# A change to a kernel

A Trainium2 kernel in raw Bass. Each change is traced through the code before it is run; then its result is given, and at the end why.

## The inputs

From the reference program:

~~~python
D_MODEL = 1024
BATCH = 1
SEQ = 512
DEPTH = 1
HEAD_DIM = 64
ATT_WIDTH = D_MODEL // 2
RWKV_WIDTH = D_MODEL - ATT_WIDTH
ATT_HEADS = ATT_WIDTH // HEAD_DIM
RWKV_HEADS = RWKV_WIDTH // HEAD_DIM
MIX_WIDTH = ATT_WIDTH + RWKV_WIDTH
DILATED_PATTERNS = ((128, 1), (512, 4), (2048, 16))
DECAY_LORA = 64
AAA_LORA = 64
GATE_LORA = 128
SHIFT_WIDTH = 3 * RWKV_WIDTH + DECAY_LORA + AAA_LORA + GATE_LORA
IN_WIDTH = 3 * ATT_WIDTH + SHIFT_WIDTH
PEER_N_KEYS = 128
PEER_N_EXPERTS = PEER_N_KEYS * PEER_N_KEYS
PEER_HEADS = 8
PEER_KEY_DIM = 256
PEER_TOPK = 16
PEER_TOKEN_BLOCK = 128
NORM_EPS = 1e-6
LNX_EPS = 64e-5
MASK_VALUE = -1e30
RET_W = 3 * D_MODEL // 8
RET_HEADS = RET_W // HEAD_DIM
HGRN_W = 3 * D_MODEL // 8
HGRN_HEADS = HGRN_W // HEAD_DIM
HGRN_DK = HEAD_DIM
GLA_W = D_MODEL // 4
GLA_HEADS = GLA_W // HEAD_DIM
GLA_DK = HEAD_DIM // 2
GLA_QK = GLA_HEADS * GLA_DK
GLA_GATE_RANK = 16
GLA_TAU = 16.0
D_MIX = RET_W + HGRN_W + GLA_W
CHUNK = 64
ROPE_BASE = 10000.0
def setup_inputs(seed=0):
    out = dict(first_inputs(seed))
    for name, value in second_inputs(seed + 1).items():
        if name != "x":
            out[name + "_2"] = value
    return out
def setup_inputs(seed=0):
    import zlib
    import numpy as np
    out = dict(_drawn_inputs(seed))
    spreads = {}
    factors = {'norm1_g': 4.017,
     'q_norm_g': 8.0,
     'k_norm_g': 8.0,
     'w_decay_up': 6.894,
     'k_k': 3.93,
     'k_a': 3.237,
     'lnx_g': 8.0,
     'lnx_b': 8.0,
     'norm2_g': 8.0,
     'peer_w_query': 3.061,
     'peer_sub_keys1': 3.006,
     'peer_sub_keys2': 3.229,
     'peer_u': 3.38,
     'peer_v': 3.004,
     'norm_mix_2': 5.812,
     'norm_ffn_2': 6.405,
     'ret_norm_2': 8.0,
     'hgrn_norm_2': 8.0,
     'gla_ba_2': 8.0,
     'gla_norm_2': 8.0,
     'router_group_b_2': 8.0,
     'router_expert_b_2': 34.868,
     'norm_final_2': 8.861}
    for name, (base, spread) in spreads.items():
        noise = np.random.default_rng([zlib.crc32(name.encode()), seed]).standard_normal(out[name].shape)
        drawn = base * np.exp(spread * noise) if base else spread * noise
        out[name] = jnp.asarray(drawn.astype(out[name].dtype))
    for name, factor in factors.items():
        out[name] = (out[name] * factor).astype(out[name].dtype)
    return out
~~~

## The kernel

This version passes the check below. Parts that the changes do not touch are left out, as marked.

~~~python
from contextlib import ExitStack
import math
import numpy as np
import concourse.bass as bass
from concourse import mybir
ALU = mybir.AluOpType
ACT = mybir.ActivationFunctionType
AX = mybir.AxisListType
F32 = mybir.dt.float32
F32R = mybir.dt.float32r
I32 = mybir.dt.int32
U32 = mybir.dt.uint32
P = 128
S = 512
TT = S // P
D = 1024
KD = D // P
HD = 64
NEG_LOG_DECAY = math.exp(-0.5)
N_KEYS, PEER_HEADS, TOPK = 128, 8, 16
HK = PEER_HEADS * TOPK
N_EXPERTS, N_GROUPS, PER_GROUP, D_EXPERT = 32, 4, 8, 256
NR = N_GROUPS + N_EXPERTS
MOE_T = 64
MOE_EXTRA = 16
MOE_PAIRS = (N_EXPERTS + MOE_EXTRA) // 2
MOE_PLAIN = N_EXPERTS - MOE_EXTRA
# ... lines 28 to 45 left out
RC = 64
RLEVELS = [2, 4, 8, 16, 32]
MIX_LEVELS = [1, 2, 4, 8, 16, 32]
def constant_tables():
# ... lines 50 to 73 left out
    bias = np.stack([logs - slope * masked for slope in slopes])
# ... lines 75 to 100 left out
class Core:
    def __init__(self, nc, dram, ctx):
        self.nc, self.dram, self.ctx = nc, dram, ctx
        self.names = {}
        self.retired, self.cleared = [], []
        self.bank = [ctx.enter_context(nc.psum_tensor(f"bank{i}", [P, S], F32)) for i in range(8)]
    def sb(self, name, shape, dt=F32, ctx=None, side=None):
        n = self.names[name] = self.names.get(name, 0) + 1
        name = name if n == 1 else f"{name}_{n}"
        return (ctx or self.ctx).enter_context(self.nc.sbuf_tensor(name, shape, dt, side=side))
    def sems(self, ctx, *names):
        held = ExitStack()
        found = []
        for name in names:
            n = self.names[name] = self.names.get(name, 0) + 1
            found.append(held.enter_context(self.nc.semaphore(name if n == 1 else f"{name}_{n}")))
        ctx.callback(self.retire, found, held)
        return found if len(found) > 1 else found[0]
# ... lines 119 to 135 left out
        at = VEC_AT[name][0]
# ... lines 137 to 152 left out
        self.core, self.items, self.issued = core, items, 0
# ... lines 154 to 171 left out
def repeat(ap, n):
    return ap.unsqueeze(2).to_broadcast([ap.shape[0], ap.shape[1], n])
def tiled(ap, n):
    return ap.unsqueeze(1).to_broadcast([ap.shape[0], n, ap.shape[1]])
def allocate(core):
    nc = core.nc
    core.x = core.sb("x", [P, KD, S])
    core.vec = core.sb("vec", [P, NVEC])
    core.ident = core.sb("ident", [P, P])
    core.ones = core.sb("ones", [P, P])
    core.headones = core.sb("headones", [P, P])
    core.mod = core.sb("mod", [P, 12 * KD])
    core.gain = core.sb("gain", [P, 4 * KD])
    core.root = core.sb("root", [P, S])
    core.h_rows = nc.dram_tensor("h_rows_kept", (S, D), F32, kind="Internal").ap()
    core.x_kept = nc.dram_tensor("x_kept", (P, KD * S), F32, kind="Internal").ap()
    core.cond_kept = nc.dram_tensor("cond_kept", (1, D), F32, kind="Internal").ap()
    core.answered = nc.dram_tensor("answered", (2 * S, D), F32, kind="Internal").ap()
# ... lines 190 to 198 left out
class Modulation:
    FIRST, NEEDED, QUARTERS = 28, 16, 64
    def __init__(self, core, st):
        self.core, self.at, self.conds = core, {}, [None, core.sb("cond_2", [P, D], ctx=st)[:, :]]
        self.dotted, self.added = core.sems(st, "mod_dotted", "mod_added")
        self.parts_added, self.next = 0, 0
    def lend(self, st, first, last, slots):
        loaded = [self.core.sems(st, f"mod_loaded{i}") for i in range(len(slots))]
        for n in range(first, last):
            i, turn = (n - first) % len(slots), (n - first) // len(slots)
# ... lines 209 to 230 left out
        core = self.core
        dve.wait_ge(self.dotted, hi)
        at = VEC_AT["ada_b"][0]
# ... lines 234 to 246 left out
        self.core, self.made = core, 0
        flat_x = core.x[:, :, :].rearrange("p k t -> p (k t)")
        self.x, self.rows, self.cond = flat_x, [flat_x[:, i * D:i * D + D] for i in range(self.PLACES)], flat_x[:, self.PLACES * D:(self.PLACES + 1) * D]
        self.kept, self.back, self.cond_loaded, self.dotted, self.added = core.sems(st, "x_kept", "x_back", "cond_loaded", "later_dotted", "later_added")
# ... lines 251 to 287 left out
        core, lo, hi = self.core, self.FIRST, self.LAST
        at = VEC_AT["ada_b"][0]
# ... lines 290 to 294 left out
def stage_first(core, zr, qk, v, h, m, bias, bias_loaded):
    nc, ring, x, bank = core.nc, core.ring, core.x, core.bank
# ... lines 297 to 310 left out
    gain, shift, rms = core.gain[:, 0:8], core.mod[:, 0:8], core.root
    with ExitStack() as st:
# ... lines 313 to 325 left out
        in_loaded, c_loaded, c2_loaded, c_squashed, squared, summed, logged, inverted, scaled, shifted = core.sems(
# ... lines 327 to 330 left out
        stay_ready, gains_ready, copied, stayed, left, emptied = core.sems(
# ... lines 332 to 334 left out
        with nc.Block() as block:
# ... lines 336 to 376 left out
            def _(pe):
# ... lines 378 to 382 left out
                for c, (i, k) in enumerate(CHUNKS):
# ... lines 384 to 394 left out
                    for f in range(tiles):
                        mine = slice(f * P, f * P + P)
# ... lines 397 to 482 left out
                def scale(k):
                    dve.scalar_tensor_tensor(out=h[:, k, :], in0=x[:, k, :], scalar=gain[:, k:k + 1], in1=rms[:, :],
                                             op0=ALU.mult, op1=ALU.mult).then_inc(scaled, 1)
# ... lines 486 to 563 left out
def stage_project(core, first, plan, rhs, only_dve=False, norm=None, root=None, router=None, ahead=None, later=None, rest=None):
# ... lines 565 to 572 left out
    with ExitStack() as st:
        r_hi, r_lo = [core.sb(n, [P, KD, S], F32R, ctx=st) for n in ("rhs_hi", "rhs_lo")]
        w_hi, w_lo = [core.sb(n, [P, CH, S], F32R, ctx=st) for n in ("w_hi", "w_lo")]
        r_upper, r_split, w_upper, w_split, chunk_used, act_emptied, dve_emptied = core.sems(
            st, "r_upper", "r_split", "w_upper", "w_split", "chunk_used", "act_emptied", "dve_emptied")
        low_summed, high_summed = core.sems(st, "low_rows_summed", "high_rows_summed")
        bank_full, scaled, shifted, squared, summed, logged = core.sems(st, "bank_full", "norm_scaled", "shifted", "squared", "norm_summed", "logged")
# ... lines 580 to 597 left out
        with nc.Block() as block:
# ... lines 599 to 717 left out
            def _(pe):
# ... lines 719 to 744 left out
                if root is not None:
                    pe.wait_ge(dve_emptied, n_dve[0])
                    pe.wait_ge(low_summed, 3)
                    pe.matmul(core.bank[0][:, :], core.ones[:, :], rhs[:, 0, :], start=True, stop=False)
                    pe.wait_ge(high_summed, 3)
                    pe.matmul(core.bank[0][:, :], core.ones[:, :], rhs[:, 4, :], start=False, stop=True).then_inc(summed, 1)
                if router is not None:
                    router.score(pe, rhs, dve_emptied, sum(n_dve))
def copy_to(dest):
    def evac(eng, psum, f):
        d = dest(f)
        if eng.engine == mybir.EngineType.Activation:
            return eng.activation(d, psum, ACT.Copy)
# ... lines 758 to 760 left out
def attention_bias(core, st):
    lent = core.ring.slots[:, 1:3, :].rearrange("p r n -> p (r n)")
    return ([lent[:, j * TT * S:(j + 1) * TT * S].rearrange("p (i t) -> p i t", i=TT) for j in range(BIASES)],
            core.sems(st, *[f"bias_loaded{j}" for j in range(BIASES)]))
def stage_attention(core, qk, v, att, m, bias, bias_loaded):
    nc, bank = core.nc, core.bank
    HEADS, SCORES = 8, 4
    GROUPS = [(p, i) for p in range(HEADS // 2) for i in range(TT)]
    UNITS = [(2 * p + h, i) for p, i in GROUPS for h in range(2)]
# ... lines 770 to 784 stand in the diff
                core.clear_used(sp)
                sp.dma_start(core.cond_kept, m.conds[1][0:1, :]).then_inc(cond_kept, 16)
                for h in range(BIASES, HEADS):
                    earlier = h - BIASES
                    sp.wait_ge(biased, PAIR * (earlier // 2) + PAIR - 1 + earlier % 2)
                    sp.dma_start(bias[h % BIASES], core.dram["att_bias"][h, :, :, :]).then_inc(bias_loaded[h % BIASES], 16)
                for j in range(BIASES):
                    sp.wait_ge(bias_loaded[j], 16 * len(range(j, HEADS, BIASES)))
                sp.wait_ge(cond_kept, 16)
            @block.tensor
            def _(pe):
                def scores(g):
                    p, i = GROUPS[g]
                    if g >= 2:
                        pe.wait_ge(biased, 2 * g - 2)
                    for h, part in ((0, 0), (1, 1), (0, 1), (1, 0)):
                        at = i * P + part * HD
                        mm = pe.matmul(score_bank(2 * g + h)[half_rows(part), :], qk[half_rows(h), p, at:at + HD], qk[half_rows(h), 4 + p, :],
                                       start=True, stop=True)
                    mm.then_inc(scored, 1)
                def turn(u):
                    pe.wait_ge(raised, u + 1)
                    if u >= 2:
                        pe.wait_ge(copied, u - 1)
# ... lines 809 to 855 stand in the diff
                    if u >= SCORES:
                        dve.wait_ge(turned, u - SCORES + 1)
                    dve.tensor_tensor(score[:, u % SCORES, :], score_bank(u)[:, :], bias[h % BIASES][:, i, :], ALU.add).then_inc(biased, 1)
# ... lines 859 to 889 stand in the diff
    for name, n in VEC_COLS:
        flat = a[name].reshape(-1)
        if name in ("q_norm_g", "k_norm_g"):
# ... lines 893 to 915 left out
def build(nc, dram, out):
    with ExitStack() as ctx:
        core = Core(nc, dram, ctx)
# ... lines 919 to 925 left out
        core.ring = WeightRing(core, [in1[i] for i in IN1_ORDER] + cuts(dram["w_out"], [512] * 2)
                               + cuts(dram["w_query"], [512] * 4) + [in2[i] for i in IN2_ORDER] + [None]
                               + cuts(dram["w_out2"], [512] * 2))
        allocate(core)
        mixed = core.sb("mixed", [P, KD, S])
# ... lines 931 to 933 left out
def first_block(core, first, mixed):
    with ExitStack() as held:
        m = Modulation(core, held)
        with ExitStack() as st:
            zr = core.sb("zr", [P, 14, S], ctx=st)
            with ExitStack() as s2:
                qk = core.sb("qk", [P, KD, S], ctx=s2)
                v = core.sb("v", [P, TT, S], ctx=s2)
                bias, bias_loaded = attention_bias(core, s2)
# ... lines 943 to 957 left out
def stage_rwkv_scan(core, zr, sig, a, kk, sel, restart, mixed, m):
    nc, bank = core.nc, core.bank
    R, K, V = 0, 4, 8
    ROUNDS, NC, NL = 8, S // RC, len(RLEVELS)
    PAIRS = ROUNDS // 2
    lam = NEG_LOG_DECAY
    UNITS, OPENING = 2 * ROUNDS, 6
    M_FIRST, M_LAST = m.FIRST, m.QUARTERS // 2
    units_of_level = lambda l: range(8 + 2 * l, min(10 + 2 * l, UNITS))
    with ExitStack() as st:
# ... lines 968 to 981 left out
        ahat, y0, u_sb, states, gain = own[14:19]
# ... lines 983 to 1014 left out
        half_rows = lambda j: slice(HD * j, HD * j + HD)
        units = lambda ap: ap.rearrange("p (u t) -> p u t", t=RC)
# ... lines 1017 to 1041 left out
        with nc.Block() as block:
# ... lines 1043 to 1065 left out
            def _(dve):
# ... lines 1067 to 1121 left out
                def chain(n, hs):
# ... lines 1123 to 1126 left out
                    mine = slice(c * RC, c * RC + RC)
# ... lines 1128 to 1305 left out
            def _(act):
# ... lines 1307 to 1336 left out
                def raise_unit(u):
                    act.wait_ge(unit_full, u + 1)
                    act.activation(rates_of_unit(u), unit_bank(u)[:, :], ACT.Tanh, scale=0.5,
                                   bias=half_bias[:, u % 2, 4 * (u // 2 % 2) + u // 4:4 * (u // 2 % 2) + u // 4 + 1]).then_inc(unit_raised, 1)
# ... lines 1341 to 1414 left out
            def _(pe):
                def turn(n, j):
                    f = pair_of(n)
                    src = (zr[:, V + f, :], alpha, beta, kappa)[j]
                    if j >= 1:
                        pe.wait_ge(ops_dve, 3 * n + j)
                    if n >= 1:
                        if j == 2:
                            pe.wait_ge(end_out, 2 * n)
                        elif j == 3:
                            pe.wait_ge(gain_out, n)
                    for c in range(NC):
                        for h in range(2):
                            mm = pe.matmul(chunk(bank[TURN_BANK[j]], c, h), chunk(src, c, h), core.ident[half_rows(h), half_rows(h)], start=True, stop=True)
                    mm.then_inc(turned, 1)
# ... lines 1430 to 1625 left out
def stage_residual(core, first, src, gate, router=None, later=None):
# ... lines 1627 to 1634 left out
class TopKeys:
    LOWEST = -3.0e38
    PARTS = 16
# ... lines 1638 to 1648 left out
        self.at = core.sb("topk_at", [P, 2, TOPK], U32, ctx=st)
        self.pos = core.sb("topk_pos", [P, TOPK], U32, ctx=st)
        self.part = core.sb("topk_part", [P, 2, TOPK], U32, ctx=st)
        self.den = core.sb("gate_den", [P, 1], ctx=st)
    def part_of_head(self, dve, g, part):
        t, h = divmod(g, PEER_HEADS)
        mine = slice(h * TOPK, h * TOPK + TOPK)
# ... lines 1656 to 1719 left out
        elif part == 12:
            settled()
            flat_part = self.partf.rearrange("p a k -> p (a k)")
            do(dve.tensor_tensor(self.pick, repeat(flat_part, TOPK), tiled(self.iota[:, :], 2 * TOPK), ALU.is_equal))
        elif part == 13:
            settled()
            do(dve.tensor_tensor(p4, p4, self.atf.unsqueeze(2).to_broadcast([P, 2, TOPK, TOPK]), ALU.mult))
        elif part == 14:
# ... lines 1728 to 1730 left out
            do(dve.tensor_reduce(self.den[:, :], self.near, AX.X, ALU.add))
        elif part == 15:
# ... lines 1733 to 1735 left out
            do(dve.reciprocal(self.den[:, :], self.den[:, :]))
            settled()
            dve.tensor_copy(self.idx[:, t, mine], self.expert).then_inc(self.head_ready, 1)
            dve.tensor_scalar(self.gates[:, t, mine], self.near, self.den[:, :], None, ALU.mult).then_inc(self.head_ready, 1)
    def raised(self, act, g):
        act.wait_ge(self.near_ready, g + 1)
        act.activation(self.near, self.near, ACT.Exp).then_inc(self.near_raised, 1)
def query_units():
# ... lines 1744 to 1752 stand in the diff
    return units, early
def stage_peer(core, first, mixed):
    nc, bank, x, ring = core.nc, core.bank, core.x, core.ring
    h2 = mixed
    DEPTH, AHEAD = 8, 2
    OWN, LENT = 7, 2
    SWITCH = 17 * OWN
    HEADS = TT * PEER_HEADS
    N = TT * HK
    ROWS_AT = (84, 94)
    gate2 = core.mod[:, 40:48]
    gain, shift = core.gain[:, 8:16], core.mod[:, 24:32]
    units, EARLY = query_units()
    at_unit = {unit: u for u, unit in enumerate(units)}
    NB, PARTS = 6, 8
    unit_bank = lambda u: bank[2 + u % NB]
    steps = [(u, part) for u in range(EARLY, len(units)) for part in range(PARTS if units[u][0] in ("q0", "q3") else 1)]
    LAST = 116
    begin = lambda n: -(-len(steps) * min(n, LAST) // LAST)
    ended = {u: n for n in range(LAST) for u, _ in steps[begin(n):begin(n + 1)]}
# ... lines 1773 to 1778 stand in the diff
    with ExitStack() as st:
        idx = core.sb("expert_idx", [P, TT, HK], U32, ctx=st)
        gates = core.sb("expert_gate", [P, TT, HK], ctx=st)
        keys = core.sb("peer_keys", [P, 2 * N_KEYS], ctx=st)
        iota = core.sb("iota16", [P, TOPK], ctx=st)
        scratch = core.sb("topk_scratch", [P, 4, S], ctx=st)
        own = core.sb("expert_rows", [P, OWN, 2 * D], ctx=st)
        hN = core.sb("h_rows", [P, 2, D], ctx=st)
# ... lines 1787 to 1799 left out
        added, root_column, table = work[:, 1548:1548 + P], work[:, 1676:1677], work[:, 1677:1680]
        first_squares = diag[:, :, :]
        later_squares = own[:, OWN - 3:OWN - 1, :].rearrange("p a d -> p (a d)")[:, 0:KD * (S - P)].rearrange("p (k t) -> p k t", t=S - P)
        gained, shift_placed, first_squared, later_squared, first_added, first_summed, later_summed, first_ranged, first_rooted, later_rooted = core.sems(
            st, "gained", "shift_placed", "first_squared", "later_squared", "first_added", "first_summed", "later_summed", "first_ranged", "first_rooted", "later_rooted")
        root_spread, head_scored, head_scaled = core.sems(st, "root_spread", "head_scored", "head_scaled")
        names = ["keys_loaded", "iota_loaded", "pool_gate", "scaled", "shifted", "slot_free", "dotted", "gelued", "weighed", "diagonal", "y_copied",
                 "y_turned", "x_added", "bank_full", "act_emptied", "squared", "norm_summed", "rooted", "gelu_loaded", "row_turned", "row_copied"]
        (keys_loaded, iota_loaded, pool_gate, scaled, shifted, slot_free, dotted, gelued, weighed, diagonal, y_copied, y_turned, x_added, bank_full,
         act_emptied, squared, summed, rooted, gelu_loaded, row_turned, row_copied) = core.sems(st, *names)
        topk = TopKeys(core, st, sc, idx, gates, scratch, iota)
# ... lines 1811 to 1846 left out
        with nc.Block() as block:
# ... lines 1848 to 1856 left out
            def _(pool):
# ... lines 1858 to 1863 left out
                pool.tensor_tensor(head_scores(1), head_scores(1), head_offset(1), ALU.add).then_inc(head_scored, 1)
                for n in range(N):
# ... lines 1866 to 1868 left out
                    if n == OWN - 1:
                        pool.wait_ge(act_emptied, at_unit[("raw_scores", 1, 0)] + 1)
                        pool.wait_ge(later_rooted, 2)
                    if n % TOPK == 0:
                        pool.wait_ge(topk.head_ready, 2 * (n // TOPK) + 2)
# ... lines 1874 to 1880 left out
                pool.wait_ge(pool_gate, N)
            @block.vector
            def _(dve):
                def invert_block(t):
                    dve.wait_ge(rooted, t + 1)
                    dve.reciprocal(core.root[:, t * P:t * P + P], core.root[:, t * P:t * P + P])
# ... lines 1887 to 1893 left out
                for k in range(KD):
                    dve.tensor_scalar(gx[:, k, 0:P], x[:, k, 0:P], gain[:, k:k + 1], None, ALU.mult).then_inc(gained, 1)
# ... lines 1896 to 1899 left out
                dve.reciprocal(core.root[:, 0:P], core.root[:, 0:P]).then_inc(first_rooted, 1)
                dve.wait_ge(iota_loaded, 16)
                dve.wait_ge(first_rooted, 1)
                u = at_unit[("raw_scores", 0, 0)]
                dve.wait_ge(act_emptied, at_unit[("offset", 0, 0)] + 1)
                dve.wait_ge(bank_full, u + 1)
                dve.scalar_tensor_tensor(out=head_scores(0), in0=shaped(u), scalar=root_column, in1=head_offset(0),
                                         op0=ALU.mult, op1=ALU.add).then_inc(head_scored, 1)
# ... lines 1908 to 1920 stand in the diff
                        dve.wait_ge(act_emptied, at_unit[("turn", 1, 1)] + 1)
                    if column == 0 and t >= 2:
                        dve.wait_ge(row_copied, 2 * (t - 1))
                    dve.wait_ge(arrived[slot_of(n)], landed[n])
                    if n >= DEPTH:
                        dve.wait_ge(gelued, n - DEPTH + 1)
# ... lines 1927 to 1934 stand in the diff
                    if t >= 1 and column == 5:
                        add_block(t - 1)
                    if t >= 1 and column == 64:
# ... lines 1938 to 1941 left out
            def _(act):
                def copy_block(t):
# ... lines 1944 to 1946 left out
                    for half in range(2):
                        act.activation(y[:, half * S:half * S + S], bank[2 * (t % 2) + half][:, :], ACT.Copy).then_inc(y_copied, 1)
                def root_block(t):
                    act.wait_ge(summed, t + 1)
                    act.activation(core.root[:, t * P:t * P + P], total[:, t * P:t * P + P], ACT.Sqrt, scale=1.0 / D, bias=1e-6).then_inc(rooted, 1)
                def square_block(t):
                    act.wait_ge(dotted, HK * (t + 1))
                    for half in range(2):
                        act.wait_ge(x_added, KD * t + 4 * half + 4)
                        ks = slice(4 * half, 4 * half + 4)
                        act.activation(squares(t)[:, ks, :], x[:, ks, t * P:t * P + P], ACT.Square).then_inc(squared, 1)
                def copy_rows(t, g):
                    act.wait_ge(row_turned, 2 * (t - 2) + g + 1)
                    act.activation(hN[:, t % 2, g * S:g * S + S], bank[7][:, :], ACT.Copy).then_inc(row_copied, 1)
                def copy_unit(u):
# ... lines 1962 to 1967 stand in the diff
                        return
                    if units[u] == ("raw_scores", 1, 0):
                        act.wait_ge(first_rooted, 1)
                        act.activation(head_scores(1), shaped(u), ACT.Identity, scale=root_column).then_inc(head_scaled, 1)
                        act.wait_ge(head_scaled, 1)
                        act.sem_inc(act_emptied, 1)
                        return
                    act.activation(dest(u), shaped(u), ACT.Copy).then_inc(act_emptied, 1)
                def square_later(half):
                    ks = slice(4 * half, 4 * half + 4)
                    act.activation(later_squares[:, ks, :], x[:, ks, P:S], ACT.Square, scale=D ** -0.5).then_inc(later_squared, 1)
                act.activation(first_squares, x[:, :, 0:P], ACT.Square, scale=D ** -0.5).then_inc(first_squared, 1)
                act.activation(table[:, 0:1], core.ones[:, 0:1], ACT.Sqrt)
                square_later(0)
                for u in range(EARLY):
                    if u == at_unit[("offset", 0, 0)]:
                        act.wait_ge(first_summed, 1)
# ... lines 1985 to 2009 stand in the diff
                for n in range(N):
                    (t, column), j = divmod(n, HK), n % DEPTH
                    if n % TOPK == 0:
                        act.wait_ge(topk.head_ready, 2 * (n // TOPK) + 2)
# ... lines 2014 to 2020 left out
                    act.activation(weight[:, j:j + 1], act_out[:, j:j + 1], ACT.Identity, scale=gates[:, t, column:column + 1]).then_inc(weighed, 1)
                    act.wait_ge(weighed, n + 1)
                    if n >= DEPTH:
                        act.wait_ge(slot_free, n - DEPTH + 1)
                    act.activation(diag[:, j, :], core.ident[:, :], ACT.Identity, scale=weight[:, j:j + 1]).then_inc(diagonal, 1)
# ... lines 2026 to 2033 stand in the diff
                        square_block(t - 1)
                    if t >= 1 and column == 49:
                        root_block(t - 1)
# ... lines 2037 to 2039 left out
                act.activation(dot[:, 0:1], core.ones[:, 0:1], ACT.Sqrt)
# ... lines 2041 to 2043 left out
            def _(pe):
                def turn_block(t):
                    pe.wait_ge(y_copied, 2 * t + 2)
                    for half in range(2):
                        if t >= 1:
                            pe.wait_ge(x_added, KD * (t - 1) + 4 * half + 4)
                        for k in range(4):
                            mm = pe.transpose(bank[4 + half][:, k * P:k * P + P], y[:, (4 * half + k) * P:(4 * half + k + 1) * P], core.ident[:, :])
                        mm.then_inc(y_turned, 1)
                def turn_rows(t, g):
                    if 2 * (t - 2) + g >= 1:
                        pe.wait_ge(row_copied, 2 * (t - 2) + g)
                    for j in range(4):
                        mm = pe.transpose(bank[7][:, j * P:j * P + P], h2[:, 4 * g + j, t * P:t * P + P], core.ident[:, :])
# ... lines 2058 to 2063 left out
                def first_query(u, part):
# ... lines 2065 to 2069 left out
                    for k in range(part % 2 * 4, part % 2 * 4 + 4):
                        pe.wait_ge(shifted, KD)
# ... lines 2072 to 2121 left out
                    pe.wait_ge(act_emptied, at_unit[("q3", tile, 0)] + 1)
# ... lines 2123 to 2126 left out
                def turn(u):
                    _, i, g = units[u]
                    pe.wait_ge(shifted, KD * (2 if i else 1))
                    for j in range(4):
                        mm = pe.transpose(unit_bank(u)[:, j * P:j * P + P], h2[:, 4 * g + j, i * P:i * P + P], core.ident[:, :])
                    return mm
# ... lines 2133 to 2193 left out
        stage_project(core, first, plan, mixed, norm=(core.gain[:, 16:24], core.mod[:, 48:56]), ahead=ahead, rest=rest)
# ... lines 2195 to 2215 left out
        self.core, self.zt, self.zg = core, zt, zg
# ... lines 2217 to 2222 left out
        self.turned = [mixed[:, i, :] for i in range(6)]
# ... lines 2224 to 2244 left out
        core, zg, keys, logs, low, u = self.core, self.zg, self.keys, self.logs, self.low, self.u
# ... lines 2246 to 2279 left out
        core, zg, zt, keys, logs, low, u, lb = self.core, self.zg, self.zt, self.keys, self.logs, self.low, self.u, self.lb
# ... lines 2281 to 2362 left out
        bank = self.core.bank
# ... lines 2364 to 2379 left out
def stage_mixer(core, zt, zg, v, mixed, lent, ahead, first, gate_tiles, rest):
    nc, bank = core.nc, core.bank
    NC, NL = S // RC, len(MIX_LEVELS)
    GATED, GLA, RET, UNITS = 3, 3, 4, 7
# ... lines 2384 to 2386 left out
    turn_bank = lambda g, n: bank[6] if g < GLA else bank[4 + n] if g < RET else bank[3]
# ... lines 2388 to 2391 left out
    with ExitStack() as st:
# ... lines 2393 to 2401 left out
        part = place[19:21]
# ... lines 2403 to 2420 left out
        SCORES = 7 * GATED + 14
# ... lines 2422 to 2427 left out
        half_rows = lambda j: slice(HD * j, HD * j + HD)
        quarter = lambda j: slice(32 * j, 32 * j + 32)
        units = lambda ap: ap.rearrange("p (u t) -> p u t", t=RC)
# ... lines 2431 to 2437 left out
        with nc.Block() as block:
# ... lines 2439 to 2463 left out
            def _(act):
# ... lines 2465 to 2517 left out
                for r in range(3):
                    spread = act.activation(by_column(dec[r]), tiled(ret_total[:, r, :], HD), ACT.Copy)
# ... lines 2520 to 2641 left out
                def scale(j):
                    row = mixed[:, ROWS[j], :]
                    name, i = GAINS[j]
                    dve.wait_ge(rms_raised, j + 1)
                    dve.wait_ge(gated, j + 1)
                    dve.scalar_tensor_tensor(out=row, in0=row, scalar=core.col(name, i), in1=sq[j], op0=ALU.mult, op1=ALU.mult).then_inc(scaled, 1)
# ... lines 2648 to 2828 left out
class Router:
    def __init__(self, core):
        self.core = core
        new = lambda name: core.ctx.enter_context(core.nc.semaphore(name))
        (self.loaded, self.zeroed, self.weighed, self.row_summed, self.square_summed, self.scored, self.scored_copied) = [
            new(name) for name in ("router_loaded", "router_zeroed", "router_weighed", "row_summed", "square_summed", "logits_scored", "scored_copied")]
        self.w_arrived = [new(f"expert_arrived{s}") for s in range(MOE_SLOTS)]
    def experts_semaphores(self):
        core = self.core
# ... lines 2838 to 2851 left out
        self.stored = [new(f"tile_stored{s}") for s in range(MOE_RING)]
# ... lines 2853 to 2855 left out
        core = self.core
        self.gain, self.shift = gain, shift
# ... lines 2858 to 2860 left out
        self.shifted = core.sb("router_shifted", [P, KD, NR], ctx=st)
# ... lines 2862 to 2867 left out
        self.table = core.sb("dispatch", [P, N_EXPERTS + MOE_EXTRA + P + MOE_PAIRS + 2 * TT + 1], ctx=st)
        self.to_jump = core.sb("to_jump", [P, N_EXPERTS], ctx=st)
        self.scores = core.sb("router_scores", [P, S], ctx=st)
# ... lines 2871 to 2911 left out
    def score(self, pe, squares, x_ready, last):
        x, weighted, ones = self.core.x, self.weighted, self.sum_column
# ... lines 2914 to 2936 left out
def pair_order():
    plain, mixed = MOE_PLAIN // 2, MOE_EXTRA
# ... lines 2939 to 2946 left out
    n, part = divmod(m, 2 * MOE_UNITS)
# ... lines 2948 to 2953 left out
    nc, bank, T, N = core.nc, core.bank, MOE_T, MOE_PAIRS
    r = router
    iota, earlier, table = r.iota, r.earlier, r.table
# ... lines 2957 to 2964 left out
        n, part = divmod(m, 2 * MOE_UNITS)
# ... lines 2966 to 2974 left out
        hN = core.sb("h_rows", [P, TT, D], ctx=st)
        root = core.sb("token_root", [P, TT], ctx=st)
        lg = core.sb("logits", [P, TT, NR], ctx=st)
        bias = core.sb("logit_bias", [P, NR], ctx=st)
# ... lines 2979 to 2985 left out
        at = core.sb("expert_at", [P, TT, 8], U32, ctx=st)
# ... lines 2987 to 3025 left out
        turned = lambda half: turned_bank[half][:, :].rearrange("p (k t) -> p k t", t=P)
        hidden = hid_bank[:, 0:NF * P].rearrange("p (f t) -> p f t", t=P)
        mine = lambda half: slice(half * T, half * T + T)
# ... lines 3029 to 3138 left out
                def turn(n, half):
                    if half == 0:
                        pe.wait_ge(r.t_arrived[n % MOE_RING], 16 * (n // MOE_RING + 1))
                    if n >= 1:
                        pe.wait_ge(r.tok_copied, 2 * (n - 1) + half + 1)
                    for k in range(HALF):
                        at = (half * HALF + k) * P
                        mm = pe.transpose(turned_bank[half][:, k * P:(k + 1) * P], tokens[:, n % MOE_RING, at:at + P], core.ident[:, :])
                    mm.then_inc(r.tile_turned, 1)
# ... lines 3148 to 3386 left out
                def scale(i):
                    dve.wait_ge(r.x_rooted, i + 1)
                    dve.reciprocal(rms[:, i, :], rms[:, i, :]).then_inc(r.x_inverted, 1)
                    dve.wait_ge(r.x_inverted, i + 1)
                    dve.wait_ge(r.x_gained, KD * (i + 1))
                    dve.tensor_tensor(buf[:, :, block_of(i)], buf[:, :, block_of(i)], tiled(rms[:, i, :], KD), ALU.mult).then_inc(r.x_scaled, 1)
# ... lines 3393 to 3412 left out
~~~

## The check

Each version is built for the chip and then run in the instruction-level simulator with its race detector on. The run must end, and the outputs must be finite and agree with the reference within bounds. A version can fail by a data race, a semaphore race, a deadlock, NaN or inf, wrong values, a read of memory that it has not written, or a refusal by the build. The simulator fills memory that was never written with NaN and refuses most reads of bytes that still belong to an earlier tile.

## Change 1, to the kernel above

~~~diff
--- before.py
+++ after.py
@@ -770,15 +770,16 @@
     N, PAIR = len(UNITS), 2 * TT
     with ExitStack() as st:
         score = core.sb("score", [P, SCORES, S], ctx=st)
-        probT = core.sb("probT", [P, 2, TT, P], ctx=st)
-        out_rows = core.sb("att_rows", [P, 2, PAIR, HD], ctx=st)
+        probT = core.sb("probT", [P, SCORES, TT, P], ctx=st)
         top = core.sb("top", [P, N], ctx=st)
         den = core.sb("den", [P, N], ctx=st)
-        scored, biased, topped, raised, turned, copied, mixed, inverse, scaled, out_turned, stored, cond_kept = core.sems(
-            st, "scored", "biased", "topped", "raised", "turned", "copied", "att_mixed", "inverse", "scaled", "out_turned", "stored", "cond_kept")
+        scored, biased, topped, raised, turned, copied, mixed, inverse, scaled, spread, stored, cond_kept = core.sems(
+            st, "scored", "biased", "topped", "raised", "turned", "copied", "att_mixed", "inverse", "scaled", "inverse_spread", "stored", "cond_kept")
         half_rows = lambda h: slice(HD * h, HD * h + HD)
         score_bank = lambda u: bank[u % SCORES]
         turn_bank = lambda u: bank[4 + u % 2]
+        out_bank = lambda n: bank[6 + n % 2]
+        att_of = lambda n: att[:, n // 2, n % 2 * 2 * P:(n % 2 + 1) * 2 * P]
         with nc.Block() as block:
             @block.sync
             def _(sp):
@@ -809,47 +810,49 @@
                     for j in range(TT):
                         mm = pe.transpose(turn_bank(u)[:, j * P:j * P + P], score[:, u % SCORES, j * P:j * P + P], core.ident[:, :])
                     mm.then_inc(turned, 1)
-                def mix(u):
-                    h, i = UNITS[u]
-                    pe.wait_ge(copied, u + 1)
-                    if u % PAIR == 0 and u >= PAIR:
-                        pe.wait_ge(scaled, u // PAIR)
-                    at = u % PAIR * HD
+                def mix(g):
+                    p, i = GROUPS[g]
+                    pe.wait_ge(copied, 2 * g + 2)
+                    if g % 2 == 0 and g >= 4:
+                        pe.wait_ge(scaled, g // 2 - 1)
+                    at = g % 2 * P
                     for j in range(TT):
-                        mm = pe.matmul(bank[6][:, at:at + HD], probT[:, u % 2, j, :], v[:, j, h * HD:h * HD + HD], start=j == 0, stop=j == TT - 1)
+                        for h in range(2):
+                            mine = slice((2 * p + h) * HD, (2 * p + h) * HD + HD)
+                            mm = pe.matmul(out_bank(g // 2)[half_rows(h), at:at + P], v[:, j, mine], probT[:, (2 * g + h) % SCORES, j, :],
+                                           start=j == 0, stop=j == TT - 1)
                     mm.then_inc(mixed, 1)
-                def turn_out(p):
-                    pe.wait_ge(scaled, p + 1)
-                    if p >= 1:
-                        pe.wait_ge(stored, p)
-                    for i in range(TT):
-                        mm = pe.transpose(bank[7][:, i * P:i * P + P], out_rows[:, p % 2, 2 * i:2 * i + 2, :].rearrange("p h d -> p (h d)"), core.ident[:, :])
-                    mm.then_inc(out_turned, 1)
+                def spread_inverse(n):
+                    pe.wait_ge(inverse, n + 1)
+                    for g in (2 * n, 2 * n + 1):
+                        at = (2 + g % 2) * P
+                        for h in range(2):
+                            mm = pe.matmul(out_bank(n)[half_rows(h), at:at + P], den[:, 2 * g + h:2 * g + h + 1].to_broadcast([P, HD]), core.ident[:, :],
+                                           start=True, stop=True)
+                    mm.then_inc(spread, 1)
                 scores(0)
                 scores(1)
                 for g in range(len(GROUPS)):
-                    for h in range(2):
-                        u = 2 * g + h
-                        turn(u)
-                        if h == 0 and g + 2 < len(GROUPS):
-                            scores(g + 2)
-                        if u >= 2:
-                            mix(u - 2)
-                    if g % TT == 2 and g >= TT:
-                        turn_out(g // TT - 1)
-                mix(N - 2)
-                mix(N - 1)
-                turn_out(HEADS // 2 - 1)
+                    turn(2 * g)
+                    if g + 2 < len(GROUPS):
+                        scores(g + 2)
+                    turn(2 * g + 1)
+                    if g >= 1:
+                        mix(g - 1)
+                    if g % 2 == 0 and g >= 2:
+                        spread_inverse(g // 2 - 1)
+                mix(len(GROUPS) - 1)
+                spread_inverse(len(GROUPS) // 2 - 1)
             @block.vector
             def _(dve):
-                def scale(p):
-                    dve.wait_ge(mixed, PAIR * (p + 1))
-                    if p >= 2:
-                        dve.wait_ge(out_turned, p - 1)
-                    mine = den[:, p * PAIR:(p + 1) * PAIR]
+                def invert(n):
+                    dve.wait_ge(raised, 4 * n + 4)
+                    mine = den[:, 4 * n:4 * n + 4]
                     dve.reciprocal(mine, mine).then_inc(inverse, 1)
-                    dve.wait_ge(inverse, p + 1)
-                    dve.tensor_tensor(out_rows[:, p % 2, :, :], bank[6][:, :].rearrange("p (u d) -> p u d", d=HD), repeat(mine, HD), ALU.mult).then_inc(scaled, 1)
+                def scale(n):
+                    dve.wait_ge(stored, n + 1)
+                    mine = att_of(n)
+                    dve.tensor_tensor(mine, mine, out_bank(n)[:, 2 * P:4 * P], ALU.mult).then_inc(scaled, 1)
                 for u, (h, i) in enumerate(UNITS):
                     dve.wait_ge(scored, u // 2 + 1)
                     dve.wait_ge(bias_loaded[h % BIASES], 16 * (h // BIASES + 1))
@@ -859,31 +862,36 @@
                     if u >= 1:
                         dve.wait_ge(biased, u)
                         dve.tensor_reduce(top[:, u - 1:u], score[:, (u - 1) % SCORES, :], AX.X, ALU.max, negate=True).then_inc(topped, 1)
-                    if u % PAIR == 3 and u >= PAIR:
-                        scale(u // PAIR - 1)
+                    if u % 4 == 1 and u >= 4:
+                        invert(u // 4 - 1)
+                        if u >= 8:
+                            scale(u // 4 - 2)
                 dve.wait_ge(biased, N)
                 dve.tensor_reduce(top[:, N - 1:N], score[:, (N - 1) % SCORES, :], AX.X, ALU.max, negate=True).then_inc(topped, 1)
-                scale(HEADS // 2 - 1)
+                invert(N // 4 - 1)
+                scale(N // 4 - 2)
+                scale(N // 4 - 1)
             @block.scalar
             def _(act):
                 def copy_turned(u):
                     act.wait_ge(turned, u + 1)
-                    if u >= 2:
-                        act.wait_ge(mixed, u - 1)
-                    act.activation(probT[:, u % 2, :, :], turn_bank(u)[:, :].rearrange("p (j t) -> p j t", j=TT), ACT.Copy).then_inc(copied, 1)
-                def store(p):
-                    act.wait_ge(out_turned, p + 1)
-                    act.activation(att[:, p, :], bank[7][:, :], ACT.Copy).then_inc(stored, 1)
+                    if u >= SCORES:
+                        act.wait_ge(mixed, u // 2 - 1)
+                    act.activation(probT[:, u % SCORES, :, :], turn_bank(u)[:, :].rearrange("p (j t) -> p j t", j=TT), ACT.Copy).then_inc(copied, 1)
+                def store(n):
+                    act.wait_ge(mixed, 2 * n + 2)
+                    act.wait_ge(spread, n + 1)
+                    act.activation(att_of(n), out_bank(n)[:, 0:2 * P], ACT.Copy).then_inc(stored, 1)
                 for u in range(N):
                     act.wait_ge(topped, u + 1)
                     act.activation(score[:, u % SCORES, :], score[:, u % SCORES, :], ACT.Exp, bias=top[:, u:u + 1],
                                    accum_out=den[:, u:u + 1]).then_inc(raised, 1)
                     if u >= 1:
                         copy_turned(u - 1)
-                    if u % PAIR == 6 and u >= PAIR:
-                        store(u // PAIR - 1)
+                    if u % 4 == 2 and u >= 4:
+                        store(u // 4 - 1)
                 copy_turned(N - 1)
-                store(HEADS // 2 - 1)
+                store(N // 4 - 1)
 def inputs_to_dram(inputs):
     a = {k: np.asarray(v) for k, v in inputs.items()}
     cols = []
@@ -1744,9 +1752,9 @@
     q0, s0 = lambda i: ("q0", i, 0), lambda i: ("s0", i, 0)
     q3, s3 = lambda tile: ("q3", tile, 0), lambda tile: ("s3", tile, 0)
     units = [(kind, h, 0) for h in range(2) for kind in ("raw", "offset", "raw_scores")]
-    units += [("turn", 0, 0), ("turn", 0, 1), q0(1), s0(1), q3(0), q3(1), s3(0), q3(2), s3(1)]
+    units += [("turn", 0, 0), ("turn", 0, 1), q0(1), s0(1)]
     early = len(units)
-    units += [q0(2), q3(3), s0(2), s3(2), q3(4), s3(3), q3(5), s3(4), q3(6), s3(5), q3(7), s3(6), q0(3), s3(7), q3(8), s0(3)]
+    units += [q0(2), s0(2), q3(0), q3(1), s3(0), q3(2), s3(1), q3(3), s3(2), q3(4), s3(3), q3(5), s3(4), q3(6), s3(5), q3(7), s3(6), q0(3), s3(7), q3(8), s0(3)]
     for tile in range(9, 2 * PEER_HEADS):
         units += [q3(tile), s3(tile - 1)]
     units += [s3(2 * PEER_HEADS - 1)] + [("turn", 1, g) for g in range(2)]
@@ -1773,6 +1781,8 @@
     last_of_item = [at_unit[("q3", 4 * i + 3, 0)] for i in range(4)]
     scored = lambda g: at_unit[("s0", g // 2, 0)] if g < PEER_HEADS else at_unit[("s3", 2 * (g % PEER_HEADS) + 1, 0)]
     slot_of = lambda n: n % OWN if n < SWITCH else (n - SWITCH) % (OWN + LENT)
+    first_parts = [[(1 + i // 15, i % 15 + 1) for i in range(30) if (2 * i // 5 if i < 15 else 6 + 2 * (i - 15) // 3) == n] for n in range(TOPK)]
+    SCALED_AT, RAISED_AT = 4, {4: 1, 13: 2}
     users = [[n for n in range(N) if slot_of(n) == j] for j in range(OWN + LENT)]
     earlier = {n: mine[i - 1] if i else None for mine in users for i, n in enumerate(mine)}
     landed = {n: 16 * (i + 1) for mine in users for i, n in enumerate(mine)}
@@ -1908,13 +1918,6 @@
                 dve.wait_ge(head_scored, 1)
                 for part in range(topk.PARTS):
                     topk.part_of_head(dve, 0, part)
-                dve.wait_ge(later_rooted, 2)
-                for k in range(KD):
-                    dve.scalar_tensor_tensor(out=h2[:, k, P:S], in0=x[:, k, P:S], scalar=gain[:, k:k + 1], in1=core.root[:, P:S],
-                                             op0=ALU.mult, op1=ALU.mult).then_inc(scaled, 1)
-                dve.wait_ge(head_scored, 2)
-                for part in range(topk.PARTS):
-                    topk.part_of_head(dve, 1, part)
                 for n in range(N):
                     (t, column), j = divmod(n, HK), n % DEPTH
                     if column == 0 and t == 1:
@@ -1927,8 +1930,21 @@
                     u = rows[slot_of(n)][:, 0:D]
                     dve.scalar_tensor_tensor(out=u, in0=u, scalar=1.0, in1=hN[:, t % 2, :], op0=ALU.mult, op1=ALU.mult,
                                              accum_out=dot[:, j:j + 1]).then_inc(dotted, 1)
+                    for g, part in first_parts[n] if n < TOPK else ():
+                        if part == 1:
+                            if g == 1:
+                                dve.wait_ge(head_scored, 2)
+                            else:
+                                dve.wait_ge(act_emptied, scored(g) + 1)
+                        topk.part_of_head(dve, g, part)
+                    if SCALED_AT <= n < SCALED_AT + KD:
+                        k = n - SCALED_AT
+                        if k == 0:
+                            dve.wait_ge(later_rooted, 2)
+                        dve.scalar_tensor_tensor(out=h2[:, k, P:S], in0=x[:, k, P:S], scalar=gain[:, k:k + 1], in1=core.root[:, P:S],
+                                                 op0=ALU.mult, op1=ALU.mult).then_inc(scaled, 1)
                     g = n // TOPK + AHEAD
-                    if g < HEADS:
+                    if n >= TOPK and g < HEADS:
                         if n % TOPK == 0:
                             dve.wait_ge(act_emptied, scored(g) + 1)
                         topk.part_of_head(dve, g, n % TOPK)
@@ -1962,6 +1978,8 @@
                     act.wait_ge(bank_full, u + 1)
                     if u in last_of_item:
                         act.sem_inc(ring.used, 1)
+                    if units[u] == ("q3", 0, 0):
+                        act.wait_ge(head_scored, 2)
                     if units[u] == ("raw_scores", 0, 0):
                         act.wait_ge(head_scored, 1)
                         act.sem_inc(act_emptied, 1)
@@ -1985,25 +2003,18 @@
                         act.activation(root_column, bank[1][:, 0:1], ACT.Sqrt, bias=1e-6).then_inc(first_ranged, 1)
                         act.activation(core.root[:, 0:P], bank[1][:, P:2 * P], ACT.Sqrt, bias=1e-6).then_inc(first_ranged, 1)
                     if u == at_unit[("raw", 1, 0)]:
+                        act.activation(table[:, 1:2], core.ones[:, 0:1], ACT.Exp)
                         square_later(1)
                         for k in range(KD):
                             act.wait_ge(root_spread, k // 4 + 1)
                             act.activation(h2[:, k, 0:P], h2[:, k, 0:P], ACT.Identity, scale=gain[:, k:k + 1], bias=shift[:, k:k + 1]).then_inc(shifted, 1)
+                        topk.raised(act, 0)
                     if u == at_unit[("q0", 1, 0)]:
-                        act.activation(table[:, 1:2], core.ones[:, 0:1], ACT.Exp)
-                        topk.raised(act, 0)
                         act.activation(table[:, 2:3], core.ones[:, 0:1], ACT.Ln)
                         act.wait_ge(later_summed, 1)
                         act.activation(core.root[:, P:S], bank[0][:, 0:S - P], ACT.Ln, bias=1e-6).then_inc(later_rooted, 1)
                         act.wait_ge(later_rooted, 1)
                         act.activation(core.root[:, P:S], core.root[:, P:S], ACT.Exp, scale=-0.5).then_inc(later_rooted, 1)
-                    if u == at_unit[("q3", 0, 0)]:
-                        act.wait_ge(head_scored, 2)
-                        for k in range(KD):
-                            act.wait_ge(scaled, k + 1)
-                            act.activation(h2[:, k, P:S], h2[:, k, P:S], ACT.Identity, bias=shift[:, k:k + 1]).then_inc(shifted, 1)
-                    if u == at_unit[("s3", 0, 0)]:
-                        topk.raised(act, 1)
                         act.activation(act_out[:, 0:1], core.ones[:, 0:1], ACT.Gelu).then_inc(gelu_loaded, 1)
                     copy_unit(u)
                 act.wait_ge(gelu_loaded, 1)
@@ -2026,8 +2037,14 @@
                     for u in range(EARLY, len(units)):
                         if ended[u] + 2 == n:
                             copy_unit(u)
-                    if n // TOPK + AHEAD < HEADS and n % TOPK == 12:
+                    if n in RAISED_AT:
+                        topk.raised(act, RAISED_AT[n])
+                    if n >= TOPK and n // TOPK + AHEAD < HEADS and n % TOPK == 12:
                         topk.raised(act, n // TOPK + AHEAD)
+                    if SCALED_AT <= n < SCALED_AT + KD:
+                        k = n - SCALED_AT
+                        act.wait_ge(scaled, k + 1)
+                        act.activation(h2[:, k, P:S], h2[:, k, P:S], ACT.Identity, bias=shift[:, k:k + 1]).then_inc(shifted, 1)
                     if t >= 1 and column == 3:
                         copy_block(t - 1)
                     if t >= 1 and column == 17:
~~~

### Trace

1. Hunks in order.
 - Attention allocation: `probT` goes to four slots, `out_rows` goes, `out_turned` becomes `spread`. `out_bank(n)` alternates banks 6 and 7, and `att_of(n)` is a 256-column piece of `att`.
 - Attention PE: `mix` works per group and yields transposed output. `spread_inverse` replaces `turn_out`.
 - Attention DVE: `invert` and an in-place `scale` on `att`.
 - Attention ACT: `copy_turned` has four slots, and `store(n)` runs every four units.
 - `query_units`: `early` is now after `s0(1)`, and the following list is reordered.
 - Peer setup: `first_parts`, `SCALED_AT`, `RAISED_AT`.
 - Peer DVE: head 1 and the `h2[:, k, P:S]` scaling move into the n loop, with head 2.
 - Peer ACT: the `head_scored` wait moves into `copy_unit`; table loads, `raised` and shifts move.

2. Attention space: `probT` grows from 4096 to 8192 bytes per partition, and `out_rows` frees 2·8·64·4 = 4096. The net is zero, and the semaphore count stays 12.

3. Attention values. `mix(g)` uses stationary `v[:, j, mine]` [128,64] and moving `probT` [128,128], giving [64,128] on rows h·64. With g = 4p+i and n = g//2, `att_of(n)` is row block p, columns (i//2)·256. This matches `at = g % 2 * P`. `spread_inverse` computes the sum over k of den[k]·I[k,t] = den[t] on 64 rows, at columns 256 + (g%2)·128, with den column 2g+h. The layouts agree.

4. Do the interleaved h=0 and h=1 accumulation groups clear each other in one bank? Their rows are 0-63 and 64-127, different quadrants. The Trainium skill's PSUM page clears bits per bank and quadrant written, so they are independent. Group 2n is complete before group 2n+1 issues `start`, and a start clears bits, not data. The spread follows both mixes on PE.

5. Bank reuse. `store(n)` waits `mixed` 2n+2 and `spread` n+1. `scale(n)` waits `stored` n+1. The next PE writer of that bank is `mix(2n+4)`, which waits `scaled` n+1: g=4 waits 1, g=14 waits 6. No reader meets a writer. `scale` has one PSUM input, which is legal for DVE.

6. `probT` slots: `copy_turned(4)` waits `mixed` 1, which is mix(0), the reader of units 0 and 1. `copy_turned(31)` waits 14, which is mix(13), the reader of units 26 and 27. Both are right.

7. Is there a cycle in attention? DVE u=5 inverts after `raised` 4. PE g=2 runs turn(5), mix(1), spread_inverse(0). ACT u=6 stores 0, and DVE u=9 waits `raised` 8 and `stored` 1. ACT raises unit 7 from `topped` 8, issued at DVE u=8. PE g=5 runs mix(4) with `scaled` 1. At the end, store(6) is at ACT u=30 and store(7) after the loop, while scale(6) and scale(7) follow the DVE loop. No cycle is present.

8. `first_parts`: head 1 parts 1..15 fall at n=0..5 (parts 11-13 at n=4, 14-15 at n=5). Head 2 parts 1..15 fall at n=6..15 (part 12 at 13, 13 and 14 at 14, 15 at 15). `RAISED_AT` places ACT at 4 and 13. Heads 1 and 2 are done before `head_ready` 4 at n=16 and 6 at n=32. Part 0 is skipped; what part 0 does is left out, so nothing is concluded from it.

9. Does the moved `head_scored` wait leave q0(2) and s0(2) uncovered? DVE waits `head_scored` 2 at n=0, and finishes head 1 at n=5. Units 10 and 11 are copied at ACT iterations 6 and 7 (step 10). ACT consumes `dot[:, j]` of that iteration; the exact wait is in left-out lines, but that data dependence places these copies after head 1. The suspicion closes on that dependence.

10. Unit schedule, by hand. The early list has 10 units, so EARLY = 10. Later units: q0 ×2 and q3 ×16 at 8 parts each = 144, s0 ×2 and s3 ×16 = 18, turn ×2 = 2. So `len(steps)` = 164, and `begin(n)` = ceil(164n/116). begin(4)=6 and begin(5)=8, so q0(2), steps 0-7, ends at n=4. s0(2), step 8, ends at 5. The copy condition is `ended[u] + 2 == n`.

11. The shifts: q3(0) starts at step 9, n=6, and needs the later h2 columns, shifted at ACT n=4..11. ACT n=11 needs `slot_free` 4, while PE has passed n=0..5 already. DVE n=11 needs `gelued` 4 and gathers that reuse slots freed by n≤4. This closes.

12. Are the scores of each head copied before DVE asks for them? At `n % TOPK == 0` DVE runs `dve.wait_ge(act_emptied, scored(g) + 1)` with g = n//16 + 2.
 - g=4, n=32: s0(2) is copied at 7. Fine.
 - g=6, n=64: `scored(6)` is at_unit[("s0",3,0)], position 20 in the new list, so unit 30, and the wait is for 31.
 - Steps before s0(3): q0(2) and q0(3) 16, q3(0)..q3(8) 72, s0(2) 1, s3(0)..s3(7) 8, total 97. So s0(3) is step 97.
 - begin(68) = ceil(96.14) = 97 and begin(69) = ceil(97.55) = 98, so `ended[30]` = 68 and ACT copies it at n = 70.

13. Does that count disagree with the passing code? There EARLY was 15 and steps 164 − 26 = 138. s0(3) was preceded by 16 + 48 + 1 + 6 = 71 steps. begin(59) = ceil(70.19) = 71, so it ended at 59 and was copied at 61, three iterations before 64. The 26 steps moved behind EARLY lift this to 70, with `LAST` still 116.

14. Can ACT reach iteration 70 while DVE stands at 64? DVE has issued dot 64 (`dotted` 65), then waits. ACT iteration 65 forms a weight from `act_out[:, j]`, the gelu of `dot[:, j]` written by DVE at n=65. The gelu and its wait are in left-out lines, but it has no other source for that value. `act_emptied` comes only from ACT `copy_unit` calls. Before iteration 70 the increments cover at most the units ended by n=67, so fewer than 31. DVE waits on ACT and ACT on DVE, on any schedule.

15. Other deadlines: g=8 at n=96 needs s3(1), step 34, ended 24, copied 26. g=15 at n=208 is after all steps. Only heads 6 and 7 miss, and g=6 is first.

16. Weighing: attention holds by count. Part 0 stays unseen. The wait for `act_emptied` 31 at DVE n=64, met only at ACT n=70, is a cycle on every schedule. The forecast is a deadlock.

Verdict before the run: it deadlocks (chance of passing: 6 in 100).

### Result

The version failed with a data race.

~~~text
RaceCondition: Single-core race (core 0)
READ(h_rows) without proper synchronization with prior op WRITE(h_rows) which is Activation instruction #539, but this READ is only synchronized with Activation instructions through #538.
Prior Instruction I-15223 : ACT Activation wait:S[bank_full_3]>=7 out=[dt.float32@h_rows_set:[[2048, 128], [1, 512]]] in=[dt.float32@bank2_set:[[512, 128], [1, 512]], 0, 1, 0] func=ActivationFunctionType.Copy  update:S[act_emptied_2]++1
Current Instruction I-11731 : DVE TensorScalarPtr wait:S[rows_arrived0]>=16 out=[dt.float32@expert_rows_set:[[14336, 128], [1, 1024]], dt.float32@expert_dot_set:[[8, 128], [1, 1]]] in=[dt.float32@expert_rows_set:[[14336, 128], [1, 1024]], 1, dt.float32@h_rows_set:[[2048, 128], [1, 1024]]] op0=AluOpType.mult reverse0=False op1=AluOpType.mult reverse1=False apply_transpose=False is_tensor_scalar_addr=False is_scalar_tensor_tensor=True is_tensor_tensor_scan=False negate_second_output=False  update:S[dotted]++1
~~~

## Trying a fix

The message: the ACT copy that waits `bank_full_3` >= 7 fills `h_rows` columns 0-511 from `bank2`. That is unit 6, `("turn", 0, 0)`. The DVE dot of n=0 reads all 1024 columns, waits only `rows_arrived0` >= 16, and is ordered through Activation #538, not #539. The deleted `later_rooted` wait before the loop had covered units 6 and 7, since ACT signals it after both. A repair must restore that order: `act_emptied` >= 8 before the first dot, as `t == 1` already does for its rows. This keeps head 1 and the scaling in the loop. The cycle of steps 12 to 14 also holds: unit 30 is copied at ACT n=70, but wanted at DVE n=64. Placing `q0(3)` and `s0(3)` earlier keeps EARLY, the opening steps and `LAST`.

~~~diff
--- before.py
+++ after.py
@@ -1755,5 +1755,5 @@
     units += [("turn", 0, 0), ("turn", 0, 1), q0(1), s0(1)]
     early = len(units)
-    units += [q0(2), s0(2), q3(0), q3(1), s3(0), q3(2), s3(1), q3(3), s3(2), q3(4), s3(3), q3(5), s3(4), q3(6), s3(5), q3(7), s3(6), q0(3), s3(7), q3(8), s0(3)]
+    units += [q0(2), s0(2), q3(0), q3(1), s3(0), q3(2), s3(1), q3(3), s3(2), q3(4), s3(3), q3(5), s3(4), q0(3), s3(5), q3(6), s0(3), q3(7), s3(6), q3(8), s3(7)]
     for tile in range(9, 2 * PEER_HEADS):
         units += [q3(tile), s3(tile - 1)]
@@ -1919,4 +1919,5 @@
                 for part in range(topk.PARTS):
                     topk.part_of_head(dve, 0, part)
+                dve.wait_ge(act_emptied, at_unit[("turn", 0, 1)] + 1)
                 for n in range(N):
                     (t, column), j = divmod(n, HK), n % DEPTH
~~~

Eight increments cover units 0 to 7, and neither row copy needs a dot, so the new wait closes no cycle. `s0(3)` becomes step 79: `begin(55)` = 78 and `begin(56)` = 80, so ACT copies it at n=57, ahead of DVE n=64. The unit set and the 164 steps stay. The risks are left-out query buffers or ring waits tied to the old order, and part 0 of heads 1 and 2; they leave moderate doubt. Chance of passing: 72 in 100.

The patched version passed the check.

The run confirms that the race and every later wait are settled. It was not run on a chip. The wait for `act_emptied` 8 cures the race: both halves of the rows are read, so both copies are needed. The reordered unit list was not tested alone; only the count shows that it was needed, and that count rests on step 14, where the gelu and its wait are in left-out lines. Its doubts about query buffers and ring waits were guesses at left-out lines.

## Why change 1 failed

Three things ordered the first dot before the change: the `later_rooted` wait ahead of the loop, head 0's `topk.raised(act, 0)`, which stood at unit 8 and now runs before unit 3, and head 1's `topk.raised(act, 1)`, which stood at unit 12 and now runs in the loop. The last two count because DVE finished both heads before the loop; its waits for `near_raised` are in left-out lines, so that part is inferred. The Trainium skill's architecture page gives the rule: engines run in parallel and only semaphores order them.

On a chip, the dot could read stale or half-written rows.

For the second fault, a wait must not count on an increment that comes, in the raising engine's program order, after work that needs the waiting engine's next instructions.

The trace in hindsight. The forecast named the wrong failure. No step visited the first read of `hN`. Step 1 recorded that the h2 scaling, the table loads and `raised` had moved. Steps 8 to 11 then checked heads, shifts and unit copies, but not whether entry to the loop was still ordered after `("turn", 0, 1)`. The code showed the gap: `dve.wait_ge(act_emptied, at_unit[("turn", 1, 1)] + 1)` stands only under `t == 1`, and block 0 had no such line.

Steps 12 to 14 recount correctly. Step 15 is false where it says that heads 6 and 7 miss: DVE asks for head 7 at n = 80, after the copy at n = 70, so only head 6 misses. The run never reached that deadlock, since the race at the start comes first, and step 16 did not allow for an earlier fault. In the patched version s0(3) is unit 26 with 79 steps before it; it ends at n = 55 and is copied at n = 57.

To carry over. When a change moves a semaphore wait, or the instruction that raises the semaphore, list every buffer the old wait covered by the other engine's program order, and find what now orders the first read and the first write of each.
